# A change to a kernel

A Trainium2 kernel in Tile. Each change is traced through the code before it is run; then its result is given, and at the end why.

## The inputs

From the reference program:

~~~python
D_MODEL = 1024
BATCH = 1
SEQ = 4096
DEPTH = 1
N_META = 16
D_MIX = D_MODEL
HEAD_DIM = 64
D_FOX = D_MIX // 2
D_RWKV = D_MIX - D_FOX
H_FOX = D_FOX // HEAD_DIM
H_RWKV = D_RWKV // HEAD_DIM
RANK_W = 64
RANK_A = 64
Q_BLOCK = 128
NORM_EPS = 1e-6
GN_EPS = 64e-5
NEG_INF = -1e30
FOX_SIZES = (D_FOX, D_FOX, D_FOX, H_FOX, D_FOX)
RWKV_SIZES = (D_RWKV, D_RWKV, D_RWKV, RANK_W, RANK_A, D_RWKV)
D_FOX_IN = sum(FOX_SIZES)
D_RWKV_IN = sum(RWKV_SIZES)
D_IN = D_FOX_IN + D_RWKV_IN
D_SHIFT = 3 * D_RWKV + RANK_W + RANK_A
kernel_name = "hymba_fox_rwkv7_hybrid_block"
_drawn_inputs = setup_inputs
def setup_inputs(seed: int = 0) -> dict:
    key = jax.random.key(seed)
    ks = jax.random.split(key, 20)
    nrm = jax.random.normal
    x = nrm(ks[0], (BATCH, SEQ, D_MODEL), jnp.float32)
    meta = nrm(ks[1], (N_META, D_MODEL), jnp.float32)
    norm_w = 1.0 + 0.1 * nrm(ks[2], (DEPTH, D_MODEL), jnp.float32)
    w_in = nrm(ks[3], (DEPTH, D_MODEL, D_IN), jnp.float32) * D_MODEL ** -0.5
    b_f = jax.random.uniform(ks[4], (DEPTH, H_FOX), jnp.float32, 1.0, 5.0)
    mu_shift = jax.random.uniform(ks[5], (DEPTH, D_SHIFT), jnp.float32)
    w0 = jax.random.uniform(ks[6], (DEPTH, D_RWKV), jnp.float32, -7.0, -1.0)
    w_up = 0.5 * nrm(ks[7], (DEPTH, RANK_W, D_RWKV), jnp.float32) * RANK_W ** -0.5
    a0 = 0.5 * nrm(ks[8], (DEPTH, D_RWKV), jnp.float32)
    a_up = 0.5 * nrm(ks[9], (DEPTH, RANK_A, D_RWKV), jnp.float32) * RANK_A ** -0.5
    k_k = 0.85 + 0.05 * nrm(ks[10], (DEPTH, D_RWKV), jnp.float32)
    k_a = 1.0 + 0.05 * nrm(ks[11], (DEPTH, D_RWKV), jnp.float32)
    r_k = 0.1 * nrm(ks[12], (DEPTH, H_RWKV, HEAD_DIM), jnp.float32)
    gn_w = 1.0 + 0.1 * nrm(ks[13], (DEPTH, D_RWKV), jnp.float32)
    gn_b = 0.02 * nrm(ks[14], (DEPTH, D_RWKV), jnp.float32)
    w_out = nrm(ks[15], (DEPTH, D_MIX, D_MODEL), jnp.float32) * D_MIX ** -0.5
    final_norm_w = 1.0 + 0.1 * nrm(ks[16], (D_MODEL,), jnp.float32)
    return {"x": x, "meta": meta, "norm_w": norm_w, "w_in": w_in, "b_f": b_f,
            "mu_shift": mu_shift, "w0": w0, "w_up": w_up, "a0": a0, "a_up": a_up,
            "k_k": k_k, "k_a": k_a, "r_k": r_k, "gn_w": gn_w, "gn_b": gn_b,
            "w_out": w_out, "final_norm_w": final_norm_w}
def setup_inputs(seed=0):
    import zlib
    import numpy as np
    out = dict(_drawn_inputs(seed))
    spreads = {}
    factors = {'w_up': 7.347, 'gn_b': 7.808}
    for name, (base, spread) in spreads.items():
        noise = np.random.default_rng([zlib.crc32(name.encode()), seed]).standard_normal(out[name].shape)
        drawn = base * np.exp(spread * noise) if base else spread * noise
        out[name] = __import__('jax').numpy.asarray(drawn.astype(out[name].dtype))
    for name, factor in factors.items():
        out[name] = (out[name] * factor).astype(out[name].dtype)
    return out
~~~

## The kernel

This version passes the check below. Parts that the changes do not touch are left out, as marked.

~~~python
import math
from contextlib import ExitStack
import concourse.bass as bass
import concourse.tile as tile
from concourse import mybir
from concourse._compat import with_exitstack
F32 = mybir.dt.float32
F32R = mybir.dt.float32r
F16 = mybir.dt.float16
BF16 = mybir.dt.bfloat16
AF = mybir.ActivationFunctionType
ALU = mybir.AluOpType
PSUM = bass.MemoryType.PSUM
DRAM = bass.MemoryType.DRAM
P = 128
D = 1024
KT = D // P
N_META = 16
HD = 64
NB = 256
C = 32
KAPPA = math.exp(-0.5)
NORM_EPS = 1e-6
GN_EPS = 64e-5
D_FOX = 512
COL_Q, COL_K, COL_V, COL_FL, COL_ZF = 0, 512, 1024, 1536, 1544
COL_R = 2056
COL_ZR = COL_R + 3 * 512 + 128
NRG = 13
U_SCALE = 2.0 ** 10
W_SCALE = 2.0 ** 15
UNSCALE = 1.0 / (U_SCALE * W_SCALE)
QK_SCALE = 2.0 ** 10
PR = (300000, 290000, 295000, 100000)
DBG = False
P_SHIFT = 15 * math.log(2.0)
@with_exitstack
def hymba_kernel(ctx: ExitStack, tc, x, meta, norm_w, w_in, b_f, mu_shift, w0, w_up, a0, a_up,
                 k_k, k_a, r_k, gn_w, gn_b, w_out, final_norm_w, out, stop_after=None):
    nc = tc.nc
    SEQ = x.shape[0]
    T = SEQ + N_META
    NFULL = SEQ // NB
    NT = SEQ // P
    TP = SEQ + P
    V, A, G, PE, SP = nc.vector, nc.scalar, nc.gpsimd, nc.tensor, nc.sync
    def mm(o, l, r, start=True, stop=True):
        PE.matmul(o, lhsT=l, rhs=r, start=start, stop=stop)
    def bc(ap, shape):
        return ap.to_broadcast(shape)
    const = ctx.enter_context(tc.tile_pool(name="const", bufs=1))
    dram = ctx.enter_context(tc.tile_pool(name="dram", bufs=1, space=DRAM))
    NBLK = NFULL + 1
    u_d = [dram.tile([P, 2, KT, NB], F16, name=f"u_d{b}") for b in range(NBLK)]
    yr_d = dram.tile([4, P, TP], F32, name="yr_d")
    ident = const.tile([P, P], F32, name="ident")
    G.memset(ident, 1.0)
    G.affine_select(out=ident, in_=ident, pattern=[[-1, P]], compare_op=ALU.is_equal, fill=0.0,
                    base=0, channel_multiplier=1)
    tri = const.tile([P, P], F32, name="tri")
    G.memset(tri, 1.0)
    G.affine_select(out=tri, in_=tri, pattern=[[1, P]], compare_op=ALU.is_ge, fill=0.0,
                    base=0, channel_multiplier=-1)
    onesb = const.tile([P, 2], BF16, name="onesb")
    G.memset(onesb, 1.0)
    blk = const.tile([P, P], F32, name="blk")
# ... lines 67 to 69 left out
    epsv = const.tile([P, 2], F32, name="epsv")
    G.memset(epsv[:, 0:1], GN_EPS)
    G.memset(epsv[:, 1:2], P_SHIFT)
    half = const.tile([P, 2], F32, name="half")
    G.memset(half[:, 0:1], -0.5)
    G.memset(half[:, 1:2], 0.5)
    nw = const.tile([P, KT], F32, name="nw")
    SP.dma_start(nw, norm_w[0].rearrange("(k p) -> p k", p=P))
    def prep_weights(pools, ranges, WU, n_out, nb_out=None, width=P):
        wpool, wps, eng = pools
        off = 0
        pieces = []
        for (c0, ncol) in ranges:
            if pieces and sum(m for (_, m) in pieces[-1][1]) + ncol <= width:
                pieces[-1][1].append((c0, ncol))
            else:
                pieces.append((off, [(c0, ncol)]))
            off += ncol
        for (off, cols) in pieces:
            n = sum(m for (_, m) in cols)
            ng = -(-n // P)
            g0 = off // P
            wst = wpool.tile([P, KT, width], F32, tag="wst", name="wst")
            a = 0
            for (c0, m) in cols:
                SP.dma_start(wst[:, :, a:a + m], w_in[0, :, c0:c0 + m].rearrange("(k p) n -> p k n", p=P))
                a += m
            eng.tensor_tensor(out=wst[:, :, :n], in0=wst[:, :, :n],
                              in1=bc(nw.unsqueeze(2), [P, KT, n]), op=ALU.mult)
            sq = WU[:, 1, :, off:off + n].bitcast(BF16)
            A.activation(sq, wst[:, :, :n], AF.Square)
            pss = wps.tile([P, 2], F32, tag="in", name="pss")
            for g in range(ng):
                m = min(P, n - g * P)
                for kt in range(KT):
                    mm(pss[:m, g:g + 1], sq[:, kt, g * P:g * P + m], onesb[:, 0:1], kt == 0, kt == KT - 1)
            ss = wpool.tile([P, 2], F32, tag="ss", name="ss")
            sc = wpool.tile([P, 2], F32, tag="sc", name="sc")
            if n < ng * P:
                V.memset(ss, 1.0)
            for g in range(ng):
                m = min(P, n - g * P)
                V.tensor_scalar(out=ss[:m, g:g + 1], in0=pss[:m, g:g + 1], scalar1=1e-30, scalar2=None,
                                op0=ALU.add)
            no = n_out[:, g0:g0 + ng]
            G.tensor_tensor(out=sc[:, :ng], in0=ss[:, :ng], in1=bc(half[:, 0:1], [P, ng]), op=ALU.pow)
            G.tensor_tensor(out=no, in0=ss[:, :ng], in1=bc(half[:, 1:2], [P, ng]), op=ALU.pow)
            psb = wps.tile([P, 256], F32, tag="in", name="psb")
            for g in range(ng):
                m = min(P, n - g * P)
                mm(psb[:, g * P:g * P + m], bc(sc[:, g:g + 1], [P, P]), ident[:, :m])
            V.scalar_tensor_tensor(out=wst[:, :, :n], in0=wst[:, :, :n], scalar=W_SCALE,
                                   in1=bc(psb[:, :n].unsqueeze(1), [P, KT, n]),
                                   op0=ALU.mult, op1=ALU.mult)
            A.activation(WU[:, 0, :, off:off + n], wst[:, :, :n], AF.Copy)
            V.tensor_tensor(out=WU[:, 1, :, off:off + n], in0=wst[:, :, :n], in1=WU[:, 0, :, off:off + n],
                            op=ALU.subtract)
            if nb_out is not None:
                psn = wps.tile([P, 256], F32, tag="in", name="psn")
                for g in range(ng):
                    m = min(P, n - g * P)
                    mm(psn[:, g * P:g * P + m], bc(n_out[:, g0 + g:g0 + g + 1], [P, P]), ident[:, :m])
                V.tensor_copy(nb_out[:, off:off + n], psn[:, :n])
    blocks = [(b, b * NB, NB) for b in range(NFULL)] + [(NFULL, SEQ, N_META)]
    def h_rows(t0, n):
        res = []
        if t0 < N_META:
            k = min(n, N_META - t0)
            res.append((0, k, meta[t0:t0 + k, :]))
        a = max(t0, N_META)
        if a < t0 + n:
            res.append((a - t0, t0 + n - a, x[a - N_META:t0 + n - N_META, :]))
        return res
    NJ = NT + 1
    q_d = [dram.tile([2, P, TP], F16, name=f"q_d{p}") for p in range(4)]
    k_d = [dram.tile([2, P, TP], F16, name=f"k_d{p}") for p in range(4)]
    v_d = [dram.tile([2, TP, P], F16, name=f"v_d{p}") for p in range(4)]
    zf_d = [dram.tile([TP, P], F32, name=f"zf_d{p}") for p in range(4)]
    zr_d = dram.tile([4, P, TP], F32, name="zr_d")
    c_d = dram.tile([8, TP], F32, name="c_d")
    yf_d = dram.tile([SEQ, D_FOX], F32, name="yf_d")
    p_d = dram.tile([NRG, P, TP], F32, name="p_d")
    blk2h = const.tile([P, 2], F32, name="blk2h")
# ... lines 153 to 155 left out
    scs = const.tile([P, 4, 2, 2], F32, name="scs")
    with ExitStack() as rs:
        wr = rs.enter_context(tc.tile_pool(name="wr", bufs=1))
        wp = rs.enter_context(tc.tile_pool(name="wp", bufs=8))
        fi = rs.enter_context(tc.tile_pool(name="fi", bufs=2))
        prj = rs.enter_context(tc.tile_pool(name="prj", bufs=2))
        ps_in = rs.enter_context(tc.tile_pool(name="ps_in", bufs=2, space=PSUM))
        ps_mm = rs.enter_context(tc.tile_pool(name="ps_mm", bufs=2, space=PSUM))
        ps_sx = rs.enter_context(tc.tile_pool(name="ps_sx", bufs=1, space=PSUM))
        ps_chz = rs.enter_context(tc.tile_pool(name="ps_chz", bufs=1, space=PSUM))
        ps_ch = rs.enter_context(tc.tile_pool(name="ps_ch", bufs=1, space=PSUM))
        ps_y = rs.enter_context(tc.tile_pool(name="ps_y", bufs=1, space=PSUM))
        nR = wr.tile([P, 14], F32, name="nR")
        s1 = wr.tile([P, 14], F32, name="s1")
        s2 = wr.tile([P, 14], F32, name="s2")
        muT = wr.tile([P, NRG], F32, name="muT")
        SP.dma_start(muT, mu_shift[0].rearrange("(g p) -> p g", p=P))
        def pvec(ap, nm):
            t = wr.tile([P, 4], F32, name=nm)
            SP.dma_start(t, ap.rearrange("(g p) -> p g", p=P))
            return t
# ... lines 177 to 182 left out
        G.tensor_scalar(out=a0T, in0=a0T, scalar1=0.5, scalar2=None, op0=ALU.mult)
        ka1 = wr.tile([P, 4], F32, name="ka1")
        ka2 = wr.tile([P, 4], F32, name="ka2")
        G.tensor_scalar(out=ka1, in0=kaT, scalar1=0.5, scalar2=None, op0=ALU.mult)
        G.tensor_scalar(out=ka2, in0=kaT, scalar1=-0.5, scalar2=1.0, op0=ALU.mult, op1=ALU.add)
        wup = wr.tile([65, 512], F32, name="wup")
        SP.dma_start(wup[0:64, :], w_up[0])
        SP.dma_start(wup[64:65, :], w0)
        aup = wr.tile([P, 512], F32, name="aup")
        SP.dma_start(aup[64:128, :], a_up[0])
        j64 = wr.tile([P, P], F32, name="j64")
        G.tensor_scalar(out=j64, in0=blk, scalar1=1.0 / HD, scalar2=None, op0=ALU.mult)
        cm = wr.tile([P, P], F32, name="cm")
        G.tensor_tensor(out=cm, in0=ident, in1=j64, op=ALU.subtract)
        mtri = wr.tile([P, P], F32, name="mtri")
# ... lines 198 to 202 left out
        mask = wr.tile([P, 64], F32, name="mask")
# ... lines 204 to 212 left out
        xinit = wr.tile([P, 8, C], F32, name="xinit")
# ... lines 214 to 218 left out
        S = wr.tile([P, 4, HD], F32, name="S0")
        V.memset(S, 0.0)
        wunit = lambda: wp.tile([P, 2, KT, 256], F16, tag="w", name="wu")
        with ExitStack() as st0:
            xp = st0.enter_context(tc.tile_pool(name="xp", bufs=2))
            wprep = st0.enter_context(tc.tile_pool(name="wprep", bufs=2))
            def make_u(bi):
                b, t0, n = blocks[bi]
                u = xp.tile([P, 2, KT, NB], F16, tag="u", name="u")
                for s in range(-(-n // P)):
                    m = min(P, n - s * P)
                    xt = xp.tile([P, D], F32, tag="xt", name="xt", bufs=3)
# ... lines 231 to 234 left out
                    xs = xp.tile([P, 2, D], F16, tag="xs", name="xs")
                    ss = xp.tile([P, 1], F32, tag="xss", name="xss")
                    rst = xp.tile([P, 1], F32, tag="xrs", name="xrs")
# ... lines 238 to 249 left out
            make_u(0)
            wR = []
            for j in range(7):
                n = min(256, NRG * P - j * 256)
                wR.append(wunit())
                g = slice(2 * j, 2 * j + n // P)
                prep_weights((wprep, ps_in, G), [(COL_R + 256 * j, n)], wR[j], nR[:, g], width=256)
                V.tensor_scalar(out=nR[:, g], in0=nR[:, g], scalar1=UNSCALE, scalar2=None, op0=ALU.mult)
                V.tensor_tensor(out=s2[:, g], in0=nR[:, g], in1=muT[:, g], op=ALU.mult)
                V.tensor_tensor(out=s1[:, g], in0=nR[:, g], in1=s2[:, g], op=ALU.subtract)
                if j == 0:
                    make_u(1)
            for bi in range(2, NBLK):
                make_u(bi)
        big = rs.enter_context(tc.tile_pool(name="big", bufs=2))
        tmpp = rs.enter_context(tc.tile_pool(name="tmpp", bufs=1))
        if DBG: tc.print_pool_usage_by_space(bass.MemoryType.SB)
        def load_u(bi):
            b, t0, n = blocks[bi]
            if n < NB:
                return u_tail
            u = fi.tile([P, 2, KT, NB], F16, tag="u", name="fu")
            SP.dma_start(u, u_d[b])
            return u
        u_tail = wr.tile([P, 2, KT, C], F16, name="u_tail")
        SP.dma_start(u_tail, u_d[NFULL][:, :, :, :C])
        phases = [[0, 1]] + [[b] for b in range(2, NFULL - 2)] + [[NFULL - 2, NFULL - 1, NFULL]]
        cars = [None] * 7
        width = [NB if n == NB else C for (_, _, n) in blocks]
        def in_proj(bi, u, j):
            t0, n = blocks[bi][1], width[bi]
            m = 1 if j == 6 else 2
            g = slice(2 * j, 2 * j + m)
            ps = ps_in.tile([P, 2, NB], F32, tag="in", name="ps_in")
            prt = fi.tile([P, 2, NB], F32, tag="prt", name="prt")
            for i in range(m):
                k = 0
                for kt in range(KT):
                    for (w, h) in ((0, 0), (0, 1), (1, 0)):
                        mm(ps[:, i, :n], wR[j][:, w, kt, i * P:(i + 1) * P], u[:, h, kt, :n], k == 0, k == 23)
                        k += 1
                A.activation(prt[:, i, :n], ps[:, i, :n], AF.Copy, scale=s1[:, 2 * j + i:2 * j + i + 1])
                V.scalar_tensor_tensor(out=prt[:, i, 1:n], in0=ps[:, i, 0:n - 1],
                                       scalar=s2[:, 2 * j + i:2 * j + i + 1],
                                       in1=prt[:, i, 1:n], op0=ALU.mult, op1=ALU.add)
            if cars[j] is not None:
                V.tensor_tensor(out=prt[:, :m, 0], in0=prt[:, :m, 0], in1=cars[j][:, :m], op=ALU.add)
            if n == NB:
                cars[j] = prj.tile([P, 2], F32, tag=f"car{j}", name="car")
                V.tensor_tensor(out=cars[j][:, :m], in0=ps[:, :m, n - 1], in1=s2[:, g], op=ALU.mult)
            SP.dma_start(p_d[g, :, t0:t0 + n].rearrange("g p t -> p g t"), prt[:, :m, :n])
        WF = wr.tile([P, 2, KT, 8], F16, name="WF")
        nfl = wr.tile([P, 1], F32, name="nfl")
        nflb = wr.tile([P, 8], F32, name="nflb")
        lf = wr.tile([P, NJ, 8], F32, name="lf")
        bfb = wr.tile([P, 8], F32, name="bfb")
        SP.dma_start(bfb, bc(b_f, [P, 8]))
        wpools = (fi, ps_in, V)
        def pair_weights(p):
            wqk, wvz = wunit(), wunit()
            n = fi.tile([P, 4], F32, tag="n", name="fn")
            nb = fi.tile([P, 2 * P], F32, tag="nb", name="fnb", bufs=4)
            prep_weights(wpools, [(COL_Q + p * P, P), (COL_K + p * P, P)], wqk, n[:, 0:2])
            prep_weights(wpools, [(COL_V + p * P, P), (COL_ZF + p * P, P)], wvz, n[:, 2:4], nb)
            V.tensor_scalar(out=nb[:, 0:P], in0=nb[:, 0:P], scalar1=0.5 / QK_SCALE, scalar2=None, op0=ALU.mult)
            V.tensor_scalar(out=nb[:, P:], in0=nb[:, P:], scalar1=UNSCALE, scalar2=None, op0=ALU.mult)
            g = fi.tile([P, 1], F32, tag="g", name="fg")
            V.tensor_tensor(out=g, in0=n[:, 0:1], in1=n[:, 1:2], op=ALU.mult)
            V.tensor_scalar(out=g, in0=g, scalar1=HD ** -0.5, scalar2=None, op0=ALU.mult)
            psg = ps_in.tile([P, 4], F32, tag="in", name="psg")
            mm(psg[:, 0:1], blk, g)
            mm(psg[:, 1:3], bc(g, [P, P]), blk2h)
            gs = fi.tile([P, 4], F32, tag="gs", name="gs")
            V.tensor_scalar(out=gs[:, 0:3], in0=psg[:, 0:3], scalar1=1e-8, scalar2=None, op0=ALU.max)
            sq = fi.tile([P, 1], F32, tag="sqs", name="sqs", bufs=4)
            V.reciprocal(sq, gs[:, 0:1])
            V.tensor_tensor(out=sq, in0=sq, in1=g, op=ALU.mult)
            V.tensor_scalar(out=sq, in0=sq, scalar1=UNSCALE * QK_SCALE, scalar2=None, op0=ALU.mult)
            sc, isc = scs[:, p, 0], scs[:, p, 1]
            V.tensor_scalar(out=sc, in0=gs[:, 1:3], scalar1=QK_SCALE ** -2, scalar2=None, op0=ALU.mult)
            V.reciprocal(isc, sc)
            V.tensor_scalar(out=isc, in0=isc, scalar1=-1.0, scalar2=None, op0=ALU.mult)
            return dict(wqk=wqk, wvz=wvz, nb=nb, sq=sq)
        def qk_block(p, w, bi, u):
            b, t0, n = blocks[bi]
            wqk = w["wqk"]
            ps = ps_in.tile([P, 2, NB], F32, tag="in", name="ps_qk")
            qk = fi.tile([P, 2, 2, NB], F16, tag="qk", name="qk")
            for j in range(2):
                i = 0
                for kt in range(KT):
                    for (ww, h) in ((0, 0), (0, 1), (1, 0)):
                        mm(ps[:, j, :n], wqk[:, ww, kt, j * P:(j + 1) * P], u[:, h, kt, :n], i == 0, i == 23)
                        i += 1
                s = w["sq"] if j == 0 else UNSCALE * QK_SCALE
                A.activation(qk[:, j, 0, :n], ps[:, j, :n], AF.Copy, scale=s)
                V.scalar_tensor_tensor(out=qk[:, j, 1, :n], in0=ps[:, j, :n], scalar=s, in1=qk[:, j, 0, :n],
                                       op0=ALU.mult, op1=ALU.subtract)
                dst = (q_d, k_d)[j][p]
                SP.dma_start(dst[:, :, t0:t0 + n].rearrange("a p t -> p a t"), qk[:, j, :, :n])
        def vz_block(p, w, bi, u):
            b, t0, n = blocks[bi]
            wvz, nb = w["wvz"], w["nb"]
            ns = -(-n // P)
            m = min(n, P)
            ps = ps_in.tile([P, 2, 2 * P], F32, tag="in", name="ps_vz")
# ... lines 356 to 361 left out
            if p == 0:
                psf = ps_in.tile([P, 2, 8], F32, tag="in", name="psf")
# ... lines 364 to 371 left out
            vt = fi.tile([P, 2, 2, 2, HD], F16, tag="vt", name="vt")
# ... lines 373 to 385 left out
            V.scalar_tensor_tensor(out=zt[:m, :ns], in0=th[:m, :ns], scalar=1.0, in1=zt[:m, :ns],
                                   op0=ALU.add, op1=ALU.mult)
            V.tensor_tensor(out=zt[:m, :ns], in0=zt[:m, :ns], in1=bc(nb[:m, 0:P].unsqueeze(1), [m, ns, P]),
                            op=ALU.mult)
            SP.dma_start(zf_d[p][t0:t0 + n].rearrange("(s t) e -> t s e", t=m), zt[:m, :ns])
        def t1k(n=256):
            return fi.tile([P, max(256, NJ * 8)], F32, tag="t1k", name="t1k", bufs=5)[:, :n]
        zn = wr.tile([P, 4], F32, name="zn")
        def gate_weights():
            wz = [wunit(), wunit()]
            for j in range(2):
                prep_weights(wpools, [(COL_ZR + 256 * j, P), (COL_ZR + 256 * j + P, P)], wz[j],
                             zn[:, 2 * j:2 * j + 2])
            V.tensor_scalar(out=zn, in0=zn, scalar1=0.5 * UNSCALE, scalar2=None, op0=ALU.mult)
            return wz
        def gate_block(wz, j, bi, u):
            b, t0, n = blocks[bi]
            ps = ps_in.tile([P, 2, NB], F32, tag="in", name="ps_zr")
            zt = fi.tile([P, 2, NB], F32, tag="prt", name="zt2")
            th = fi.tile([P, 2, NB], F32, tag="prt", name="th2")
            for g in range(2):
                i = 0
                for kt in range(KT):
                    for (ww, h) in ((0, 0), (0, 1), (1, 0)):
                        mm(ps[:, g, :n], wz[j][:, ww, kt, g * P:(g + 1) * P], u[:, h, kt, :n], i == 0, i == 23)
                        i += 1
                A.activation(zt[:, g, :n], ps[:, g, :n], AF.Copy, scale=zn[:, 2 * j + g:2 * j + g + 1])
                A.activation(th[:, g, :n], ps[:, g, :n], AF.Tanh, scale=zn[:, 2 * j + g:2 * j + g + 1])
            V.scalar_tensor_tensor(out=zt[:, :, :n], in0=th[:, :, :n], scalar=1.0, in1=zt[:, :, :n],
                                   op0=ALU.add, op1=ALU.mult)
            SP.dma_start(zr_d[2 * j:2 * j + 2, :, t0:t0 + n].rearrange("g p t -> p g t"), zt[:, :, :n])
        def forget():
            N = NJ * 8
            xx, e, s, s2_, acc = (t1k(N) for _ in range(5))
            j8 = lambda t: t.rearrange("p (j h) -> p j h", h=8)
            V.tensor_tensor(out=j8(xx), in0=lf, in1=bc(bfb.unsqueeze(1), [P, NJ, 8]), op=ALU.add)
            V.scalar_tensor_tensor(out=e, in0=xx, scalar=-1.0, in1=xx, op0=ALU.mult, op1=ALU.max)
            A.activation(e, e, AF.Exp, scale=-1.0)
            V.tensor_scalar(out=s, in0=e, scalar1=2.0, scalar2=None, op0=ALU.add)
            V.reciprocal(s, s)
            V.tensor_tensor(out=s, in0=s, in1=e, op=ALU.mult)
            V.tensor_tensor(out=s2_, in0=s, in1=s, op=ALU.mult)
            V.tensor_scalar(out=acc, in0=s2_, scalar1=2.0 / 15, scalar2=2.0 / 13, op0=ALU.mult, op1=ALU.add)
            for dd in (11, 9, 7, 5, 3, 1):
                V.tensor_tensor(out=acc, in0=acc, in1=s2_, op=ALU.mult)
                V.tensor_scalar(out=acc, in0=acc, scalar1=2.0 / dd, scalar2=None, op0=ALU.add)
            V.tensor_tensor(out=acc, in0=acc, in1=s, op=ALU.mult)
            V.scalar_tensor_tensor(out=lf.rearrange("p j h -> p (j h)"), in0=xx, scalar=0.0, in1=acc,
                                   op0=ALU.min, op1=ALU.subtract)
            last = fi.tile([8, 2], F32, tag="rowl", name="rowl")
            V.memset(last, 0.0)
            for j0 in range(0, NJ, 4):
                k = min(4, NJ - j0)
                psc = ps_in.tile([8, 4, P], F32, tag="in", name="fpsc")
                for j in range(k):
                    mm(psc[:, j], lf[:, j0 + j], tri)
                row = fi.tile([8, 4 * P], F32, tag="row", name="row", bufs=1)
                for j in range(k):
                    V.tensor_scalar(out=row[:, j * P:(j + 1) * P], in0=psc[:, j],
                                    scalar1=last[:, 0:1] if j == 0 else row[:, j * P - 1:j * P],
                                    scalar2=None, op0=ALU.add)
                last = fi.tile([8, 2], F32, tag="rowl", name="rowl")
                V.tensor_copy(last[:, 0:1], row[:, k * P - 1:k * P])
                SP.dma_start(c_d[:, j0 * P:(j0 + k) * P], row[:, :k * P])
        for ph in phases:
            us = [load_u(bi) for bi in ph]
            for j in range(7):
                for bi, u in zip(ph, us):
                    in_proj(bi, u, j)
        V.memset(lf, 0.0)
        for ps_ in ((0, 1), (2, 3)):
            with tc.high_priority(offset=PR[3]):
                if ps_[0] == 0:
                    prep_weights(wpools, [(COL_FL, 8)], WF, nfl, nflb)
                    V.tensor_scalar(out=nflb, in0=nflb, scalar1=UNSCALE, scalar2=None, op0=ALU.mult)
                ws = [pair_weights(p) for p in ps_]
                if ps_[0] == 2:
                    wz = gate_weights()
            for ph in phases:
                us = [load_u(bi) for bi in ph]
                for p, w in zip(ps_, ws):
                    for f in (qk_block, vz_block):
                        for bi, u in zip(ph, us):
                            f(p, w, bi, u)
                if ps_[0] == 2:
                    for j in range(2):
                        for bi, u in zip(ph, us):
                            gate_block(wz, j, bi, u)
            if ps_[0] == 0:
                with tc.high_priority(offset=PR[3]):
                    forget()
        def rwkv_pre(pr, n, o, ns, t0):
# ... lines 478 to 480 left out
            Rr, Kk, Vv = pr[:, 0:4, sl], pr[:, 4:8, sl], pr[:, 8:12, sl]
            v4 = lambda ap: ap.rearrange("p g (c t) -> p g c t", t=C)
            v3 = lambda ap: ap.rearrange("p g (c t) -> p (g c) t", t=C)
            B4 = lambda t4: bc(t4.unsqueeze(2), [P, 4, ns])
            tw = tmpp.tile([65, P], F32, tag="tw", name="tw")
            V.memset(tw[64:65, :], 1.0)
            A.activation(tw[0:64, :ns], pr[0:64, 12, sl], AF.Tanh)
            psw = ps_mm.tile([P, 512], F32, tag="mm", name="psw")
            mm(psw[:ns], tw[:, :ns], wup)
            thw = tmpp.tile([P, 512], F32, tag="t1", name="thw")
            A.activation(thw[:ns], psw[:ns], AF.Tanh, scale=0.5)
            V.tensor_scalar(out=thw[:ns], in0=thw[:ns], scalar1=1.0, scalar2=None, op0=ALU.add)
            psc = ps_mm.tile([P, 4, P], F32, tag="mm", name="psc")
            for g in range(4):
                mm(psc[:, g, :ns], thw[:ns, g * P:(g + 1) * P], mtri[:ns, :ns])
            Pt = tmpp.tile([P, 4, 4, C + 1], F32, tag="Pt", name="Pt")
# ... lines 497 to 499 left out
            PC = big.tile([P, 4, nch], F32, tag="PC", name="PC")
            V.tensor_copy(PC, Pt[:, :, :, C])
            iP = tmpp.tile([P, 4, ns], F32, tag="iP", name="iP")
            A.activation(iP, psc[:, :, :ns], AF.Exp, scale=-1.0)
            psa = ps_mm.tile([P, 4, P], F32, tag="mm", name="psa")
            for g in range(4):
                mm(psa[:, g, :ns], aup[64:128, g * P:(g + 1) * P], pr[64:128, 12, sl])
            tha = tmpp.tile([P, 4, ns], F32, tag="tha", name="tha")
            for g in range(4):
                A.activation(tha[:, g], psa[:, g, :ns], AF.Tanh, scale=0.5, bias=a0T[:, g:g + 1])
            kk0 = tmpp.tile([P, 4, ns], F32, tag="kk0", name="kk0")
            V.tensor_tensor(out=kk0, in0=Kk, in1=B4(kkT), op=ALU.mult)
            t1 = tmpp.tile([P, 4, ns], F32, tag="t1", name="t1")
            A.activation(t1, kk0, AF.Square)
            pss = ps_mm.tile([P, 8], F32, tag="mm", name="psk")
            for g in range(4):
                mm(pss[:ns, 2 * g:2 * g + 2], t1[:, g], blk2h)
            rn2 = tmpp.tile([P, 8], F32, tag="rn2", name="rn2")
            V.tensor_scalar(out=rn2[:ns], in0=pss[:ns], scalar1=2.0, scalar2=2e-12, op0=ALU.mult, op1=ALU.add)
            V.reciprocal(rn2[:ns], rn2[:ns])
            psr = ps_mm.tile([P, 4, P], F32, tag="mm", name="psr")
# ... lines 521 to 526 left out
            AR = big.tile([P, 4, 4, 2, C], F32, tag="AR", name="AR")[:, :, :nch]
            BK = tmpp.tile([P, 4, 4, 2, C], F32, tag="BK", name="BK")[:, :, :nch]
# ... lines 529 to 539 left out
            psbo = ps_mm.tile([P, 4, P], F32, tag="mm", name="psbo")
            mm(psbo[:, :, :ns], blk, tha)
            bon = big.tile([P, 4, ns], F32, tag="bon", name="bon")
            V.tensor_tensor(out=bon, in0=psbo[:, :, :ns], in1=Vv, op=ALU.mult)
            SC = big.tile([P, 4, 4, 2 * C], F32, tag="SC", name="SC")
            AB = tmpp.tile([P, 4, 4, C], F32, tag="t1", name="AB")
            for c0 in range(0, nch, 2):
                w = min(2, nch - c0)
                psx = ps_sx.tile([P, 2, 4, 64], F32, tag="sx", name="psx")
# ... lines 549 to 565 left out
            BT = big.tile([P, 4, 4, 64], F32, tag="BT", name="BT")
            UV = big.tile([P, 4, 4, 64], F32, tag="UV", name="UV")
            prf = pr.rearrange("p g t -> p (g t)")
            for c0 in range(0, nch, 2):
                w = min(2, nch - c0)
                for which in range(2):
                    pst = ps_sx.tile([P, 2, 4, 64], F32, tag="sx", name="pst")
# ... lines 573 to 584 left out
            a_d = dram.tile([nh, C, C], F32, name="a_d", tag="a_d", bufs=3)
            x_d = dram.tile([nh, C, C], F32, name="x_d", tag="x_d", bufs=3)
# ... lines 587 to 589 left out
            Am = tmpp.tile([P, C * C], F32, tag="Am", name="Am")
# ... lines 591 to 594 left out
            X = tmpp.tile([P, 8, C], F32, tag="X", name="X", bufs=2)
            tm = tmpp.tile([P, 8, C], F32, tag="tm", name="tm")
# ... lines 597 to 604 left out
            XT = big.tile([P, 4, 4, C], F32, tag="XT", name="XT")
# ... lines 606 to 609 left out
        def chain_z(st, c):
            psz = ps_chz.tile([P, 4, HD], F32, tag="chz", name="psz")
            SC, UV, AR = st["SC"], st["UV"], st["AR"]
            for g in range(4):
                for hp in range(2):
                    q = slice(64 * hp, 64 * hp + 64)
                    z = slice(64 * hp, 64 * hp + 32)
                    mm(psz[z, g], SC[q, c, g, 0:C], UV[q, c, g], True, False)
                    mm(psz[z, g], AR[q, g, c, 0], S[q, g], False, True)
            return psz
        def chain_y(st, c, S0):
            SC, UV, AR, psy = st["SC"], st["UV"], st["AR"], st["psy"]
            for g in range(4):
                for hp in range(2):
                    q = slice(64 * hp, 64 * hp + 64)
                    yo = psy[q, g, c * C:(c + 1) * C]
                    mm(yo, S0[q, g], AR[q, g, c, 1], True, False)
                    mm(yo, UV[q, c, g], SC[q, c, g, C:2 * C], False, True)
        def rwkv_chain(st):
            nonlocal S
            XT, BT, UV, PC = st["XT"], st["BT"], st["UV"], st["PC"]
            st["psy"] = ps_y.tile([P, 4, P], F32, tag="y", name="psy")
            late = None
            for c in range(st["nch"]):
                spc = tmpp.tile([P, 4, HD], F32, tag="spc", name="spc")
                V.tensor_tensor(out=spc, in0=S, in1=bc(PC[:, :, c:c + 1], [P, 4, HD]), op=ALU.mult)
                psz = chain_z(st, c)
                Z = tmpp.tile([P, 4, HD], F32, tag="Z", name="Z", bufs=2)
# ... lines 638 to 641 left out
                psu = ps_ch.tile([P, 4, HD], F32, tag="ch", name="psu")
# ... lines 643 to 648 left out
                pso = ps_ch.tile([P, 4, HD], F32, tag="ch", name="pso")
# ... lines 650 to 653 left out
                Sn = tmpp.tile([P, 4, HD], F32, tag="S", name="S", bufs=3)
                V.tensor_tensor(out=Sn, in0=pso, in1=spc, op=ALU.add)
                late = (c, S)
                S = Sn
            chain_y(st, *late)
        def rwkv_post(st):
            ns, t0, psy, bon = st["ns"], st["t0"], st["psy"], st["bon"]
            Y = tmpp.tile([P, 4, ns], F32, tag="Y", name="Y")
            A.activation(Y, psy[:, :, :ns], AF.Copy)
            psd = ps_mm.tile([P, 4, P], F32, tag="mm", name="psd")
            mm(psd[:, :, :ns], cm, Y)
            sq = tmpp.tile([P, 4, ns], F32, tag="sqd", name="sqd")
            A.activation(sq, psd[:, :, :ns], AF.Square)
            psv = ps_mm.tile([P, 4, P], F32, tag="mm", name="psv")
# ... lines 668 to 679 left out
        def pre(k):
            t0, ns = subs[k]
            pr = prj.tile([P, NRG, P], F32, tag="pr", name="pr")
            if ns < P:
                V.memset(pr[:, 8:12, ns:ns + C], 0.0)
            SP.dma_start(pr[:, :, :ns], p_d[:, :, t0:t0 + ns].rearrange("g p t -> p g t"))
            return rwkv_pre(pr, P, 0, ns, t0)
        AHEAD = 2
        with tc.high_priority(offset=PR[1]):
# ... lines 689 to 698 left out
    if stop_after == "R":
        with tc.tile_pool(name="dbg", bufs=2) as dbg:
            for g in range(4):
                for i in range(0, T, 512):
                    w = min(512, T - i)
                    t = dbg.tile([P, 512], F32, name="dbgt")
# ... lines 705 to 707 left out
    with ExitStack() as fs:
        fw = fs.enter_context(tc.tile_pool(name="fw", bufs=1))
        at = fs.enter_context(tc.tile_pool(name="at", bufs=2))
        ps_q = fs.enter_context(tc.tile_pool(name="fps_q", bufs=3, space=PSUM))
        ps_o = fs.enter_context(tc.tile_pool(name="fps_o", bufs=2, space=PSUM))
        dmask = fw.tile([P, P], F32, name="dmask")
        G.memset(dmask, 0.0)
        G.affine_select(out=dmask, in_=dmask, pattern=[[-1, P]], compare_op=ALU.is_ge, fill=-1e38,
                        base=0, channel_multiplier=1)
        def attention(p, hp, at):
            h = 2 * p + hp
            q0 = 64 * hp
            Kt = at.tile([P, T], F16, tag="K", name="K")
            for a in range(2):
                SP.dma_start(Kt[64 * a:64 * a + 64, :], k_d[p][a, q0:q0 + 64, :T])
            Vt = at.tile([P, NJ, P], F16, tag="V", name="Vt")
            SP.dma_start(Vt[:, :NT], v_d[p][hp, :SEQ].rearrange("(j t) e -> t j e", t=P))
            SP.dma_start(Vt[:N_META, NT], v_d[p][hp, SEQ:T])
            cb = at.tile([P, T], F32, tag="cb", name="cb")
            SP.dma_start(cb, bc(c_d[h:h + 1, :T], [P, T]))
            V.tensor_scalar(out=cb, in0=cb, scalar1=scs[:, p, 1, hp:hp + 1], scalar2=None, op0=ALU.mult)
            for i in range(NT):
                if i % 4 == 0:
                    g = min(4, NT - i)
                    t0 = N_META + i * P
                    Q = at.tile([P, 2, 4 * P], F16, tag="Q", name="Q")
# ... lines 734 to 737 left out
                    Zt = at.tile([P, 4, HD], F32, tag="Z", name="Zt")
                    SP.dma_start(Zt[:, :g], zf_d[p][t0:t0 + g * P, q0:q0 + 64].rearrange("(s t) e -> t s e", t=P))
                W = N_META + P * (i + 1)
                qs = slice((i % 4) * P, (i % 4) * P + P)
                sp = at.tile([P, T], F32, tag="sp", name="sp")
                mt = at.tile([P, 16], F32, tag="mt", name="mt")
                cbm = at.tile([P, P], F32, tag="cbm", name="cbm")
                G.tensor_tensor(out=cbm, in0=cb[:, W - P:W], in1=dmask, op=ALU.add)
                ni = 0
                def ttr(ps, a, b, c1):
                    nonlocal ni
                    V.tensor_tensor_reduce(out=sp[:, a:b], in0=ps, in1=c1, scale=scs[:, p, 0, hp:hp + 1],
                                           scalar=(-3e38 if ni == 0 else mt[:, ni - 1:ni]),
                                           op0=ALU.add, op1=ALU.max, accum_out=mt[:, ni:ni + 1])
                    ni += 1
                for a in range(0, W, 1024):
                    b = min(a + 1024, W)
                    ps = ps_q.tile([P, 1024], F32, tag="q", name="ps_q")
# ... lines 756 to 764 left out
                nm = at.tile([P, 4], F32, tag="nm", name="nm")
# ... lines 766 to 769 left out
                pso = ps_o.tile([P, P], F32, tag="o", name="ps_o")
                for a in range(0, W, 2048):
# ... lines 772 to 774 left out
                    hl = at.tile([P, 2 * 2048], F16, tag="hl", name="hl")[:, :2 * nt * P]
# ... lines 776 to 780 left out
                    ht = at.tile([P, 32, P], F16, tag="ht", name="ht")[:, :2 * nt]
# ... lines 782 to 788 left out
                o1 = at.tile([P, HD], F32, tag="o1", name="o1")
# ... lines 790 to 796 left out
    if stop_after == "F":
        with tc.tile_pool(name="dbg", bufs=2) as dbg:
            for i in range(NT):
                t = dbg.tile([P, D_FOX], F32, name="dbgt")
# ... lines 801 to 803 left out
    with ExitStack() as os_:
        ow = os_.enter_context(tc.tile_pool(name="ow", bufs=1))
        op = os_.enter_context(tc.tile_pool(name="op", bufs=2))
        ps_t = os_.enter_context(tc.tile_pool(name="ops_t", bufs=2, space=PSUM))
        ps_p = os_.enter_context(tc.tile_pool(name="ops_p", bufs=2, space=PSUM))
        OH = ow.tile([P, KT, D], F32R, name="OH")
        OL = ow.tile([P, KT, D], F32R, name="OL")
        fnw = ow.tile([P, D], F32, name="fnw")
        SP.dma_start(fnw, bc(final_norm_w.unsqueeze(0), [P, D]))
        for kt in range(KT):
            wt = op.tile([P, D], F32, tag="wt", name="wt")
# ... lines 815 to 817 left out
        for i in range(NT):
            t0 = N_META + i * P
            yf = op.tile([P, D_FOX], F32, tag="yf", name="yf")
            SP.dma_start(yf, yf_d[i * P:(i + 1) * P])
            yr = op.tile([P, 4, P], F32, tag="yr", name="yr")
            zr = op.tile([P, 4, P], F32, tag="zr", name="zr")
            SP.dma_start(yr, yr_d[:, :, t0:t0 + P].rearrange("g p t -> p g t"))
            SP.dma_start(zr, zr_d[:, :, t0:t0 + P].rearrange("g p t -> p g t"))
            xt = op.tile([P, D], F32, tag="xt", name="oxt")
            SP.dma_start(xt, x[i * P:(i + 1) * P])
            yH = op.tile([P, KT, P], F32R, tag="yH", name="yH")
            yL = op.tile([P, KT, P], F32R, tag="yL", name="yL")
            pst = ps_t.tile([P, 4, P], F32, tag="t", name="ps_t")
# ... lines 831 to 837 left out
            psp = ps_p.tile([P, 2, 512], F32, tag="p", name="ps_p")
# ... lines 839 to 844 left out
            h = op.tile([P, D], F32, tag="h", name="h")
            V.tensor_tensor(out=h, in0=psp.rearrange("p c n -> p (c n)"), in1=xt, op=ALU.add)
            ss = op.tile([P, 2], F32, tag="ss", name="oss")
# ... lines 848 to 852 left out
_INS = ['x', 'meta', 'norm_w', 'w_in', 'b_f', 'mu_shift', 'w0', 'w_up', 'a0', 'a_up', 'k_k', 'k_a', 'r_k',
        'gn_w', 'gn_b', 'w_out', 'final_norm_w']
def kernel(**inputs):
# ... lines 856 to 862 left out
    for name in _INS:
# ... lines 864 to 867 left out
        args.append(nc.dram_tensor(f"in_{name}_dram", a.shape, _mybir.dt.from_np(a.dtype), kind="ExternalInput").ap())
    shape = arrays["in_x_dram"].shape
    args.append(nc.dram_tensor("out_0_dram", shape, _mybir.dt.from_np(_np.dtype("float32")), kind="ExternalOutput").ap())
# ... lines 871 to 875 left out
~~~

## The check

Each version is built for the chip and then run in the instruction-level simulator with its race detector on. The run must end, and the outputs must be finite and agree with the reference within bounds. A version can fail by a data race, a semaphore race, a deadlock, NaN or inf, wrong values, a read of memory that it has not written, or a refusal by the build. The simulator fills memory that was never written with NaN and refuses most reads of bytes that still belong to an earlier tile. Tile gives a tile its slot at its first write; tiles of one tag take their slots in the order in which the code first writes them, while other ready work may be reordered; a deadlock over slots is found when the kernel is built.

## Change 1, to the kernel above

~~~diff
--- before.py
+++ after.py
@@ -31,7 +31,8 @@
 W_SCALE = 2.0 ** 15
 UNSCALE = 1.0 / (U_SCALE * W_SCALE)
 QK_SCALE = 2.0 ** 10
-PR = (300000, 290000, 295000, 100000)
+PR = (300000, 290000, 295000)
+PREP = (10, 26, 0)
 DBG = False
 P_SHIFT = 15 * math.log(2.0)
 @with_exitstack
@@ -85,10 +86,8 @@
             else:
                 pieces.append((off, [(c0, ncol)]))
             off += ncol
-        for (off, cols) in pieces:
+        def load(off, cols):
             n = sum(m for (_, m) in cols)
-            ng = -(-n // P)
-            g0 = off // P
             wst = wpool.tile([P, KT, width], F32, tag="wst", name="wst")
             a = 0
             for (c0, m) in cols:
@@ -96,8 +95,15 @@
                 a += m
             eng.tensor_tensor(out=wst[:, :, :n], in0=wst[:, :, :n],
                               in1=bc(nw.unsqueeze(2), [P, KT, n]), op=ALU.mult)
+            A.activation(WU[:, 1, :, off:off + n].bitcast(BF16), wst[:, :, :n], AF.Square)
+            return wst
+        for (off, cols) in pieces:
+            wst = load(off, cols)
+            yield
+            n = sum(m for (_, m) in cols)
+            ng = -(-n // P)
+            g0 = off // P
             sq = WU[:, 1, :, off:off + n].bitcast(BF16)
-            A.activation(sq, wst[:, :, :n], AF.Square)
             pss = wps.tile([P, 2], F32, tag="in", name="pss")
             for g in range(ng):
                 m = min(P, n - g * P)
@@ -114,22 +120,22 @@
             no = n_out[:, g0:g0 + ng]
             G.tensor_tensor(out=sc[:, :ng], in0=ss[:, :ng], in1=bc(half[:, 0:1], [P, ng]), op=ALU.pow)
             G.tensor_tensor(out=no, in0=ss[:, :ng], in1=bc(half[:, 1:2], [P, ng]), op=ALU.pow)
-            psb = wps.tile([P, 256], F32, tag="in", name="psb")
+            yield
+            psb = wps.tile([P, 2, 256], F32, tag="in", name="psb")
             for g in range(ng):
                 m = min(P, n - g * P)
-                mm(psb[:, g * P:g * P + m], bc(sc[:, g:g + 1], [P, P]), ident[:, :m])
+                mm(psb[:, 0, g * P:g * P + m], bc(sc[:, g:g + 1], [P, P]), ident[:, :m])
+                if nb_out is not None:
+                    mm(psb[:, 1, g * P:g * P + m], bc(n_out[:, g0 + g:g0 + g + 1], [P, P]), ident[:, :m])
             V.scalar_tensor_tensor(out=wst[:, :, :n], in0=wst[:, :, :n], scalar=W_SCALE,
-                                   in1=bc(psb[:, :n].unsqueeze(1), [P, KT, n]),
+                                   in1=bc(psb[:, 0, :n].unsqueeze(1), [P, KT, n]),
                                    op0=ALU.mult, op1=ALU.mult)
+            if nb_out is not None:
+                V.tensor_copy(nb_out[:, off:off + n], psb[:, 1, :n])
             A.activation(WU[:, 0, :, off:off + n], wst[:, :, :n], AF.Copy)
             V.tensor_tensor(out=WU[:, 1, :, off:off + n], in0=wst[:, :, :n], in1=WU[:, 0, :, off:off + n],
                             op=ALU.subtract)
-            if nb_out is not None:
-                psn = wps.tile([P, 256], F32, tag="in", name="psn")
-                for g in range(ng):
-                    m = min(P, n - g * P)
-                    mm(psn[:, g * P:g * P + m], bc(n_out[:, g0 + g:g0 + g + 1], [P, P]), ident[:, :m])
-                V.tensor_copy(nb_out[:, off:off + n], psn[:, :n])
+            yield
     blocks = [(b, b * NB, NB) for b in range(NFULL)] + [(NFULL, SEQ, N_META)]
     def h_rows(t0, n):
         res = []
@@ -253,7 +259,8 @@
                 n = min(256, NRG * P - j * 256)
                 wR.append(wunit())
                 g = slice(2 * j, 2 * j + n // P)
-                prep_weights((wprep, ps_in, G), [(COL_R + 256 * j, n)], wR[j], nR[:, g], width=256)
+                for _ in prep_weights((wprep, ps_in, G), [(COL_R + 256 * j, n)], wR[j], nR[:, g], width=256):
+                    pass
                 V.tensor_scalar(out=nR[:, g], in0=nR[:, g], scalar1=UNSCALE, scalar2=None, op0=ALU.mult)
                 V.tensor_tensor(out=s2[:, g], in0=nR[:, g], in1=muT[:, g], op=ALU.mult)
                 V.tensor_tensor(out=s1[:, g], in0=nR[:, g], in1=s2[:, g], op=ALU.subtract)
@@ -288,6 +295,7 @@
                     for (w, h) in ((0, 0), (0, 1), (1, 0)):
                         mm(ps[:, i, :n], wR[j][:, w, kt, i * P:(i + 1) * P], u[:, h, kt, :n], k == 0, k == 23)
                         k += 1
+            for i in range(m):
                 A.activation(prt[:, i, :n], ps[:, i, :n], AF.Copy, scale=s1[:, 2 * j + i:2 * j + i + 1])
                 V.scalar_tensor_tensor(out=prt[:, i, 1:n], in0=ps[:, i, 0:n - 1],
                                        scalar=s2[:, 2 * j + i:2 * j + i + 1],
@@ -305,14 +313,9 @@
         bfb = wr.tile([P, 8], F32, name="bfb")
         SP.dma_start(bfb, bc(b_f, [P, 8]))
         wpools = (fi, ps_in, V)
-        def pair_weights(p):
-            wqk, wvz = wunit(), wunit()
-            n = fi.tile([P, 4], F32, tag="n", name="fn")
-            nb = fi.tile([P, 2 * P], F32, tag="nb", name="fnb", bufs=4)
-            prep_weights(wpools, [(COL_Q + p * P, P), (COL_K + p * P, P)], wqk, n[:, 0:2])
-            prep_weights(wpools, [(COL_V + p * P, P), (COL_ZF + p * P, P)], wvz, n[:, 2:4], nb)
-            V.tensor_scalar(out=nb[:, 0:P], in0=nb[:, 0:P], scalar1=0.5 / QK_SCALE, scalar2=None, op0=ALU.mult)
-            V.tensor_scalar(out=nb[:, P:], in0=nb[:, P:], scalar1=UNSCALE, scalar2=None, op0=ALU.mult)
+        def pair_weights(p, w):
+            wqk, n = wunit(), fi.tile([P, 4], F32, tag="n", name="fn")
+            yield from prep_weights(wpools, [(COL_Q + p * P, P), (COL_K + p * P, P)], wqk, n[:, 0:2])
             g = fi.tile([P, 1], F32, tag="g", name="fg")
             V.tensor_tensor(out=g, in0=n[:, 0:1], in1=n[:, 1:2], op=ALU.mult)
             V.tensor_scalar(out=g, in0=g, scalar1=HD ** -0.5, scalar2=None, op0=ALU.mult)
@@ -329,7 +332,14 @@
             V.tensor_scalar(out=sc, in0=gs[:, 1:3], scalar1=QK_SCALE ** -2, scalar2=None, op0=ALU.mult)
             V.reciprocal(isc, sc)
             V.tensor_scalar(out=isc, in0=isc, scalar1=-1.0, scalar2=None, op0=ALU.mult)
-            return dict(wqk=wqk, wvz=wvz, nb=nb, sq=sq)
+            w.update(wqk=wqk, sq=sq)
+            yield
+            wvz = wunit()
+            nb = fi.tile([P, 2 * P], F32, tag="nb", name="fnb", bufs=4)
+            yield from prep_weights(wpools, [(COL_V + p * P, P), (COL_ZF + p * P, P)], wvz, n[:, 2:4], nb)
+            V.tensor_scalar(out=nb[:, 0:P], in0=nb[:, 0:P], scalar1=0.5 / QK_SCALE, scalar2=None, op0=ALU.mult)
+            V.tensor_scalar(out=nb[:, P:], in0=nb[:, P:], scalar1=UNSCALE, scalar2=None, op0=ALU.mult)
+            w.update(wvz=wvz, nb=nb)
         def qk_block(p, w, bi, u):
             b, t0, n = blocks[bi]
             wqk = w["wqk"]
@@ -341,6 +351,7 @@
                     for (ww, h) in ((0, 0), (0, 1), (1, 0)):
                         mm(ps[:, j, :n], wqk[:, ww, kt, j * P:(j + 1) * P], u[:, h, kt, :n], i == 0, i == 23)
                         i += 1
+            for j in range(2):
                 s = w["sq"] if j == 0 else UNSCALE * QK_SCALE
                 A.activation(qk[:, j, 0, :n], ps[:, j, :n], AF.Copy, scale=s)
                 V.scalar_tensor_tensor(out=qk[:, j, 1, :n], in0=ps[:, j, :n], scalar=s, in1=qk[:, j, 0, :n],
@@ -391,14 +402,16 @@
         def t1k(n=256):
             return fi.tile([P, max(256, NJ * 8)], F32, tag="t1k", name="t1k", bufs=5)[:, :n]
         zn = wr.tile([P, 4], F32, name="zn")
-        def gate_weights():
-            wz = [wunit(), wunit()]
-            for j in range(2):
-                prep_weights(wpools, [(COL_ZR + 256 * j, P), (COL_ZR + 256 * j + P, P)], wz[j],
-                             zn[:, 2 * j:2 * j + 2])
-            V.tensor_scalar(out=zn, in0=zn, scalar1=0.5 * UNSCALE, scalar2=None, op0=ALU.mult)
-            return wz
-        def gate_block(wz, j, bi, u):
+        def gate_weights(j, w):
+            w["wz"] = wunit()
+            yield from prep_weights(wpools, [(COL_ZR + 256 * j, P), (COL_ZR + 256 * j + P, P)], w["wz"],
+                                    zn[:, 2 * j:2 * j + 2])
+            V.tensor_scalar(out=zn[:, 2 * j:2 * j + 2], in0=zn[:, 2 * j:2 * j + 2], scalar1=0.5 * UNSCALE,
+                            scalar2=None, op0=ALU.mult)
+        def forget_weights():
+            yield from prep_weights(wpools, [(COL_FL, 8)], WF, nfl, nflb)
+            V.tensor_scalar(out=nflb, in0=nflb, scalar1=UNSCALE, scalar2=None, op0=ALU.mult)
+        def gate_block(w, j, bi, u):
             b, t0, n = blocks[bi]
             ps = ps_in.tile([P, 2, NB], F32, tag="in", name="ps_zr")
             zt = fi.tile([P, 2, NB], F32, tag="prt", name="zt2")
@@ -407,8 +420,9 @@
                 i = 0
                 for kt in range(KT):
                     for (ww, h) in ((0, 0), (0, 1), (1, 0)):
-                        mm(ps[:, g, :n], wz[j][:, ww, kt, g * P:(g + 1) * P], u[:, h, kt, :n], i == 0, i == 23)
+                        mm(ps[:, g, :n], w["wz"][:, ww, kt, g * P:(g + 1) * P], u[:, h, kt, :n], i == 0, i == 23)
                         i += 1
+            for g in range(2):
                 A.activation(zt[:, g, :n], ps[:, g, :n], AF.Copy, scale=zn[:, 2 * j + g:2 * j + g + 1])
                 A.activation(th[:, g, :n], ps[:, g, :n], AF.Tanh, scale=zn[:, 2 * j + g:2 * j + g + 1])
             V.scalar_tensor_tensor(out=zt[:, :, :n], in0=th[:, :, :n], scalar=1.0, in1=zt[:, :, :n],
@@ -434,12 +448,12 @@
                                    op0=ALU.min, op1=ALU.subtract)
             last = fi.tile([8, 2], F32, tag="rowl", name="rowl")
             V.memset(last, 0.0)
-            for j0 in range(0, NJ, 4):
-                k = min(4, NJ - j0)
-                psc = ps_in.tile([8, 4, P], F32, tag="in", name="fpsc")
+            for j0 in range(0, NJ, 2):
+                k = min(2, NJ - j0)
+                psc = ps_in.tile([8, 2, P], F32, tag="in", name="fpsc")
                 for j in range(k):
                     mm(psc[:, j], lf[:, j0 + j], tri)
-                row = fi.tile([8, 4 * P], F32, tag="row", name="row", bufs=1)
+                row = fi.tile([8, 2 * P], F32, tag="row", name="row")
                 for j in range(k):
                     V.tensor_scalar(out=row[:, j * P:(j + 1) * P], in0=psc[:, j],
                                     scalar1=last[:, 0:1] if j == 0 else row[:, j * P - 1:j * P],
@@ -447,33 +461,36 @@
                 last = fi.tile([8, 2], F32, tag="rowl", name="rowl")
                 V.tensor_copy(last[:, 0:1], row[:, k * P - 1:k * P])
                 SP.dma_start(c_d[:, j0 * P:(j0 + k) * P], row[:, :k * P])
-        for ph in phases:
-            us = [load_u(bi) for bi in ph]
-            for j in range(7):
-                for bi, u in zip(ph, us):
-                    in_proj(bi, u, j)
+        wd = [{} for _ in range(6)]
+        unit = lambda f, *a: lambda bi, u: f(*a, bi, u)
+        passes = [
+            ([unit(lambda j, bi, u: in_proj(bi, u, j), j) for j in range(7)], []),
+            ([unit(f, p, wd[p]) for p in (0, 1) for f in (qk_block, vz_block)],
+             [forget_weights(), pair_weights(0, wd[0]), pair_weights(1, wd[1])]),
+            ([unit(f, p, wd[p]) for p in (2, 3) for f in (qk_block, vz_block)]
+             + [unit(gate_block, wd[4 + j], j) for j in range(2)],
+             [pair_weights(2, wd[2]), pair_weights(3, wd[3]), gate_weights(0, wd[4]), gate_weights(1, wd[5])])]
         V.memset(lf, 0.0)
-        for ps_ in ((0, 1), (2, 3)):
-            with tc.high_priority(offset=PR[3]):
-                if ps_[0] == 0:
-                    prep_weights(wpools, [(COL_FL, 8)], WF, nfl, nflb)
-                    V.tensor_scalar(out=nflb, in0=nflb, scalar1=UNSCALE, scalar2=None, op0=ALU.mult)
-                ws = [pair_weights(p) for p in ps_]
-                if ps_[0] == 2:
-                    wz = gate_weights()
-            for ph in phases:
+        chain_gens = lambda gens: (x for g in gens for x in g)
+        prep, n_ahead = iter(()), 0
+        for i, (units, _) in enumerate(passes):
+            for _ in prep:
+                pass
+            prep = chain_gens(passes[i + 1][1]) if i < 2 else iter(())
+            budget = PREP[i]
+            for ip, ph in enumerate(phases):
                 us = [load_u(bi) for bi in ph]
-                for p, w in zip(ps_, ws):
-                    for f in (qk_block, vz_block):
-                        for bi, u in zip(ph, us):
-                            f(p, w, bi, u)
-                if ps_[0] == 2:
-                    for j in range(2):
-                        for bi, u in zip(ph, us):
-                            gate_block(wz, j, bi, u)
-            if ps_[0] == 0:
-                with tc.high_priority(offset=PR[3]):
-                    forget()
+                for j, f in enumerate(units):
+                    for bi, u in zip(ph, us):
+                        f(bi, u)
+                        if ip == len(phases) - 1 and j > 0:
+                            next(prep, None)
+                            next(prep, None)
+                        elif 4 <= ip < len(phases) - 1 and budget > 0:
+                            budget -= 1
+                            next(prep, None)
+            if i == 1:
+                forget()
         def rwkv_pre(pr, n, o, ns, t0):
             nch = ns // C
             nq = 4 * nch
~~~

### Trace

1. The diff in order.
   - `PR` loses its fourth entry; `PREP = (10, 26, 0)` is new.
   - `prep_weights` becomes a generator with three yields per piece. DMA, scaling and `Square` move into `load`. `psb` grows to `[P, 2, 256]` and takes over from `psn` (tag "in").
   - The `wR` loop drains the generator.
   - `in_proj`, `qk_block` and `gate_block` evacuate PSUM after both matmul groups.
   - `pair_weights`, `gate_weights` and `forget_weights` are generators, of which the first two fill the dicts `wd`; `wunit()` calls come later.
   - `forget` uses steps of 2, `fpsc` `[8, 2, P]` and `row` `[8, 256]` with two buffers.
   - A driver interleaves preparation with the three passes; `forget()` loses its priority block.

2. Every generator must be driven, or its body never runs. The `wR` loop uses `for _ in prep_weights(...): pass`. The others use `yield from` inside generators chained by `chain_gens`, and `for _ in prep: pass` at the top of the next pass drains the rest. Before pass 1, `wd[0]`, `wd[1]`, `WF` and `nflb` are therefore complete; before pass 2, `wd[2..5]` and `zn` are. The scaling of `nflb` and `zn` follows its `yield from`, so the drain includes it. The printed uses of `PR[3]` are both removed; lines 689 to 698 are left out and prove nothing.

3. Arguments. `unit(qk_block, p, wd[p])` calls `qk_block(p, wd[p], bi, u)`; `unit(gate_block, wd[4 + j], j)` matches `gate_block(w, j, bi, u)`. `unit` binds `f` and `a` per call, so no loop variable is captured late. Keys `wqk`, `sq`, `wvz`, `nb` and `wz` are set before the passes that read them.

4. PSUM sharing in `psb`. `[P, 2, 256]` fp32 is 2048 bytes, exactly one bank, the size of `ps_in`'s other tiles, so the pool does not grow. Both halves are written with `start=True`. Does the second matmul's start damage the first? The Trainium skill's PSUM page says the start clears the written-bits of the bank, not its data, and overwrites its own columns. Each of these matmuls is complete in itself, so nothing later accumulates on the cleared bits. VectorE's reads follow all the matmuls of the piece in code, and Tile orders accesses to the bank. For `n = 8`, columns 0 to 7 of each half are written and only `:n` is read. `nfl` is full because `ss` is memset to 1.0 first.

5. The evacuation loops. In `in_proj`, group `i = 0` finishes its 24 matmuls before `i = 1` starts; the second start clears bits but the first sum is already final. Reads now come after both groups, over columns that both have written; for `j = 6`, `m = 1` restricts both loops. The `qk` and gate loops recompute or index by their own `j` or `g`. Values are unchanged.

6. The slots of tag "w" are the main suspicion: `bufs=8`, while `wR` holds seven. Can a new unit ask for a slot whose holder is still needed by later code? Sizes first: `NFULL = 16` and `phases` has 14 entries: `[0,1]`, twelve singles, `[14,15,16]`. The middle clause covers `ip` 4 to 12. With width 128, a two-range unit is two pieces, six yields. A pair is 6 + 1 + 6 = 13 yields; `forget_weights` is 3.

7. Pass 0 by hand. The budget of 10 gives seven resumptions at `ip = 4` and three at `ip = 5`. Resumptions 1 to 3 are the forget weights, 4 to 9 `wqk0` (eighth slot), 10 the yield after `w.update`. The ninth unit `wvz0` begins at resumption 11. That falls in the last phase after `j = 1`, first block, when all three reads by `j = 0` of `wR[0]` have been written in code. Resumptions 11 to 16 use up `j = 1`. Number 17, after the first block of `j = 2`, opens `wqk1`; `wR[1]` was last used at `j = 1`, block 16. Number 24, after the first block of `j = 3`, opens `wvz1`; `wR[2]` ended at `j = 2`. Chain end is number 30; 10 + 36 = 46 are available. Each new unit follows its predecessor's last reader, so no slot cycle forms.

8. Pass 1. The live units are four: `wqk0`, `wvz0`, `wqk1`, `wvz1`; the other four slots belong to `wR[3..6]`, whose last reads were in pass 0. Budget 26 = 13 + 13 covers pairs 2 and 3, taking exactly those four, and 9 × 4 = 36 calls are offered. Resumption 27 opens `wz0` after `j = 1`'s first block in the last phase; `wqk0` ended at `j = 0`. Resumption 33, after the first block of `j = 2`, opens `wz1`; `wvz0` ended at `j = 1`, block 16. Pass 2 then needs six units. The count closes with nothing missing.

9. Tiles held across a yield include `wst`, `sc`, `n`, `nb`, `sqs` and the bf16 squares in `WU[:, 1]`. Only one preparation is open at a time, and the `wst`, `sc` and `n` tags of `fi` have two buffers. "in" tiles `pss`, `psb` and `psg` are written and read between two yields, so no block finds one pending. No printed block writes the half-built `WU`. `nb` and `sqs` have four buffers for four pairs. `vz_block` is partly left out; its hidden lines are not judged.

10. `forget` now: `NJ = 33`, so `j0` = 0, 2, ..., 32, with `k = 1` on the last; `c_d[:, 4096:4224]` ends at `TP = 4224`. `row` takes 2 × 1 KiB against 1 × 2 KiB. The carry reads the old `last[:, 0:1]` before the new one is written from `row[:, k*P-1:k*P]`. A suspended preparation at this point holds no "in" tile. `lf` is complete since pass 1's blocks precede it.

11. Cross-tag hold: `wst` for `wvz0` can sit loaded while its `WU` write waits for `wR[0]`'s release. Release needs `in_proj` of `j = 0` in the last phase, which uses "in", `prt` and `u`, none held by that preparation. The hold resolves.

12. Weighing: the riskiest access is the `Square` into `wvz0`, the ninth unit over eight slots. It closes on `ip == len(phases) - 1 and j > 0` together with the budget of exactly 10; 26 does the same for `wz0`. No fault was found in arithmetic, PSUM groups or first reads. The forecast is a pass, with the left-out lines as the remaining doubt.

Verdict before the run: it passes the check (chance of passing: 90 in 100).

### Result

The version passed the check.

## Why change 1 passed

A near version deadlocked:

~~~text
DeadlockException: Deadlock detected!
Tile wu_11240 (needed by I-11244, InstActivation from kernel.py::98) is waiting for a slot of tag 'w' of pool 'wp' (bufs=8); all of that tag's slots are held by wu_10203, wu_10730, wu_3044, wu_6431, wu_6829, wu_7292, wu_9110, wu_9691.
Tile wst_12323 (needed by I-12324, InstDMACopy from kernel.py::94) is waiting for a slot of tag 'wst' (without tag= or offset=, a tile's tag is its name) of pool 'fi' (bufs=2); all of that tag's slots are held by wst_11241, wst_12018.
Tile fu_11897 (needed by I-11898, InstDMACopy from kernel.py::279) is waiting for a slot of tag 'u' of pool 'fi' (bufs=2); all of that tag's slots are held by fu_11321, fu_11609.
[cut]
~~~

From that version to this one:

~~~diff
--- before.py
+++ after.py
@@ -33,5 +33,5 @@
 QK_SCALE = 2.0 ** 10
 PR = (300000, 290000, 295000)
-PREP = (9, 28, 0)
+PREP = (10, 26, 0)
 DBG = False
 P_SHIFT = 15 * math.log(2.0)
@@ -481,8 +481,11 @@
             for ip, ph in enumerate(phases):
                 us = [load_u(bi) for bi in ph]
-                for f in units:
+                for j, f in enumerate(units):
                     for bi, u in zip(ph, us):
                         f(bi, u)
-                        if ip >= 4 and (budget > 0 or ip == len(phases) - 1):
+                        if ip == len(phases) - 1 and j > 0:
+                            next(prep, None)
+                            next(prep, None)
+                        elif 4 <= ip < len(phases) - 1 and budget > 0:
                             budget -= 1
                             next(prep, None)
~~~

The risk is the eight slots of tag 'w'. During pass 1 they hold four units being read and the four for pairs 2 and 3, so `wz0` needs the slot of `wqk0`, which `qk_block` reads through the last phase. Preparation takes 13 yields per pair; `PREP` 26 stops there, and `ip == len(phases) - 1 and j > 0` lets resumption 27 open `wz0` only once `j = 0` has passed all three blocks.

The near version's 28 reaches 27 and 28 in phase `ip` 10. Resumption 27 issues the `Square` into `wz0`, `wu_11240` by order of ids, which matches the activation the message names. All eight slots are held. Resumption 28 writes code for `pss` in tag "in" ahead of the `ps_qk` of phases 11 to 13. `pss` needs the `Square`, the `Square` needs the slot of `wqk0`, and that slot needs those later blocks, which queue behind `pss`. The "in" link is likely; the message is cut. The waiting `wst_12323` and `fu_11897` follow from it.

The old loop, with no `j > 0`, would open `wz0` after block 14 of `j = 0` even at 26; not run. The deciding rule, first writes of one tag in code order, is the stated Tile rule; the slot wait is in the message.

On a chip. No chip run of this version is shown, and a pass in the simulator leaves that open.

The trace in hindsight. The forecast was right. Steps 7 and 8 decided it: 3 + 6 + 1 = 10 resumptions precede `wvz0`, 13 + 13 = 26 precede `wz0`, and 27 and 33 fall after the last readers of `wqk0` and `wvz0`. Step 12 ranks the `Square` into `wvz0` as riskiest, yet the near version's held list shows four earlier-pass units placed and the block at the ninth unit of pass 1; the trace covers that with "26 does the same for `wz0`". Step 8 did not say what would follow if `pss` queued ahead of later blocks in tag "in". Step 9 left the hidden lines of `vz_block` open; the pass settles them for the simulator.

To carry over. When preparation is interleaved with passes that share a tag's slots, count which resumption opens each new tile, and check that the last reader of the slot it takes already stands earlier in the code, before any tile of another shared tag waits on it.
